# A change to a kernel

A Trainium2 kernel in raw Bass. Each change is traced through the code before it is run; then its result is given, and at the end why.

## The inputs

From the reference program:

~~~python
D_MODEL = 1024
BATCH = 1
SEQ = 512
DEPTH = 1
PLE_DIM = 256
M_HEADS = 4
M_HEAD_DIM = 128
M_WIDTH = M_HEADS * M_HEAD_DIM
M_CHUNK = 64
A_HEADS = 8
A_KV_GROUPS = 2
A_HEAD_DIM = 64
A_WIDTH = A_HEADS * A_HEAD_DIM
KV_WIDTH = A_KV_GROUPS * A_HEAD_DIM
CMP_BLOCK = 32
CMP_STRIDE = 16
CMP_HIDDEN = 128
SEL_BLOCK = 64
N_SELECT = 16
WINDOW = 512
A_Q_BLOCK = 32
ALIBI_MAX = 8.0
MIX_WIDTH = M_WIDTH + A_WIDTH
IN_WIDTH = 4 * M_WIDTH + 2 * M_HEADS + A_WIDTH + 6 * KV_WIDTH + 3 * A_HEADS
D_FF = 2048
CONV_WIDTH = 3
EPS = 1e-6
NEG = -1e30
BIG = 1e30
DEPTH_2 = 2
GRID_W = 64
N_META = 16
HEAD_DIM = 64
ATTN_HEADS = 8
ATTN_KV_HEADS = 2
ATTN_GROUP = ATTN_HEADS // ATTN_KV_HEADS
ATTN_WIDTH = ATTN_HEADS * HEAD_DIM
ATTN_KV_WIDTH = ATTN_KV_HEADS * HEAD_DIM
NA_HEADS = 8
NA_WIDTH = NA_HEADS * HEAD_DIM
NA_KH_MAX = 8
NA_KW = 16
Q_BLOCK = 128
ROPE_THETA = 10000.0
IN_COLS = ATTN_WIDTH * 2 + ATTN_KV_WIDTH * 2 + NA_WIDTH * 4 + D_MODEL * 2
_drawn_inputs = setup_inputs
def setup_inputs(seed=0):
    out = dict(first_inputs(seed))
    for name, value in second_inputs(seed + 1).items():
        if name != "x":
            out[name + "_2"] = value
    return out
def setup_inputs(seed=0):
    import zlib
    import numpy as np
    out = dict(_drawn_inputs(seed))
    spreads = {}
    factors = {'mlstm_norm_g': 3.014,
     'cmp_pos_k': 8.0,
     'cmp_pos_v': 8.0,
     'conv_b': 6.287,
     'ple_norm_g': 7.346,
     'norm_g_2': 6.982,
     'q_norm_g_2': 8.0,
     'k_norm_g_2': 8.0,
     'na_rpb_2': 8.0}
    for name, (base, spread) in spreads.items():
        noise = np.random.default_rng([zlib.crc32(name.encode()), seed]).standard_normal(out[name].shape)
        drawn = base * np.exp(spread * noise) if base else spread * noise
        out[name] = __import__('jax').numpy.asarray(drawn.astype(out[name].dtype))
    for name, factor in factors.items():
        out[name] = (out[name] * factor).astype(out[name].dtype)
    return out
~~~

## The kernel

This version passes the check below. Parts that the changes do not touch are left out, as marked.

~~~python
import math
from contextlib import ExitStack
import concourse.bass as bass
import numpy as np
from concourse import mybir
F32, F32R, BF16 = mybir.dt.float32, mybir.dt.float32r, mybir.dt.bfloat16
ALU, ACT, AX = mybir.AluOpType, mybir.ActivationFunctionType, mybir.AxisListType
P = 128
S, D = 512, 1024
KT, TT = D // P, S // P
EPS, NEG = 1e-6, -1e30
PLE, FF = 256, 2048
MH, MD = 4, 128
AH, AG, AD = 8, 2, 64
NH = 8
CB, CS, CH = 32, 16, 128
NC = (S - CB) // CS + 1
MW, AW, KW = MH * MD, AH * AD, AG * AD
# ... lines 19 to 24 left out
FOUR_ROWS = 4 * 4 * S
# ... lines 26 to 28 left out
GW, ROWS = 64, S // 64
# ... lines 30 to 34 left out
def constants():
# ... lines 36 to 68 left out
    cc, jj = (q // ROWS)[:, None], (np.arange(2 * P) // ROWS)[None, :]
# ... lines 70 to 82 left out
    at, out = 0, {}
# ... lines 84 to 87 left out
class Tally:
# ... lines 89 to 92 left out
    reduce_max = reduce_sum = tensor_tensor_scan = tensor_tensor_reduce = step
# ... lines 94 to 99 left out
    def wait_ge(self, sem, value):
        if self.passed.get(sem.name, 0) < value:
            self.e.wait_ge(sem, value)
            self.passed[sem.name] = value
    def close(self, stage):
        self.ends[stage] = self.latest
class Signal:
# ... lines 107 to 111 left out
    def __call__(self, *event):
        self.n += self.step
        assert not self.counted or self.value[event] == self.n, (self.sem.name, event)
        assert self.counted or event not in self.value, (self.sem.name, event)
# ... lines 116 to 119 left out
    def at(self, *event):
        return self.sem, self.value[event] if self.counted else self.value.get(event, self.step)
# ... lines 122 to 126 left out
    def at(self, *event):
        for s in self.signals:
            if s.has(*event):
                return s.at(*event)
        assert not self.signals[0].counted, event
        return self.signals[0].at(*event)
# ... lines 133 to 146 left out
def program(nc, A):
    ctx = ExitStack()
    with ctx:
        def semaphore(name):
            return ctx.enter_context(nc.semaphore(name))
        PE, AC, DV, PO, SP = queues = [Queue(e, n) for e, n in (
            (nc.tensor, "pe"), (nc.scalar, "act"), (nc.vector, "dve"), (nc.gpsimd, "pool"), (nc.sync, "sp"))]
# ... lines 154 to 168 left out
        def region(size):
            at = cursor[0]
            cursor[0] += size + (-size) % 64
            assert cursor[0] <= nc.sbuf_usable_end, (cursor[0], nc.sbuf_usable_end)
            return at
        def place(name, shape, dt, at):
            t = nc.alloc_sbuf_tensor_at(name, shape, dt, offset=at)
            n = 2 if dt == BF16 else 4
            return t, at + n * math.prod(shape[1:]) + (-n * math.prod(shape[1:])) % 64
# ... lines 178 to 180 left out
        X = fixed("x_feature_major", [P, KT, T2])
# ... lines 182 to 185 left out
        assert g_at == h_at + 2 * 4 * KT * T2
        G_hi, g_mid = place("g_hi", [P, KT, T2], F32R, g_at)
        G_lo, _ = place("g_lo", [P, KT, T2], F32R, g_mid)
        UNIT = 2048
        RING, AHEAD = 3, 2
        raw_at = [region(4 * UNIT) for _ in range(RING)]
# ... lines 192 to 196 left out
        ident, ones = fixed("identity", [P, P]), fixed("ones", [P, P])
# ... lines 198 to 201 left out
        kcT, vcn = fixed("kc", [P, 32]), fixed("vc", [32, KW])
# ... lines 203 to 205 left out
        work_at = cursor[0]
# ... lines 207 to 209 left out
        x_squares, _ = place("x_squares", [P, D], F32, work_at)
        R, R_END = cursor[0], nc.sbuf_usable_end
        bank = ctx.enter_context(nc.psum_tensor("bank", [P, 8, 512], F32))
        x_rows, _ = place("x_rows", [P, TT, D], F32, g_at)
        c = R
# ... lines 215 to 219 left out
        ag_rows, _ = place("branch_gate_rows", [P, S], F32, c)
# ... lines 221 to 223 left out
        assert c <= R_END, c
        row_1, pieces_1 = WT[:, :, TT - 1, 0:S // 2], [WT[:, i, TT - 1, 0:S // 2] for i in range(2)]
        gr = {n: g4[:, i, :] for i, n in enumerate(("f", "a", "b", "i", "m"))}
        c = g_at
        aqT, c = place("aq", [P, 4, S], F32, c)
        kvT, c = place("kv", [P, 4, S], F32, c)
        vs, c = place("vs", [P, 2, TT, KW], F32, c)
        ag, c = place("ag", [P, TT, 3 * AH], F32, c)
# ... lines 232 to 235 left out
        den, c = place("mlstm_den", [P, 4], F32, c)
        diag0, c = place("diag0", [P, 2, P], F32, c)
        msq_of, c = place("square_scratch", [P, P], F32, c)
        ndist, c = place("distance", [P, S], F32, c)
        cb, c = place("cmp_bias", [P, TT, AH * 32], F32, c)
        cv, c = place("cmp_valid", [P, TT, 32], F32, c)
        cw2, c = place("cmp_w2", [P, 2, 2 * AD], F32, c)
        assert c <= g_end, c - g_at
        vT, _ = place("v_features", [P, S], F32, work_at)
        c = work_at
        block, c = place("cmp_blocks", [P, CB, 2 * NC], F32, c)
        hid, c = place("cmp_hidden", [P, 4, 32], F32, c)
# ... lines 248 to 264 stand in the diff
        assert c <= R_END, (c, R_END)
        p_rows, c = place("p_rows", [P, TT, PLE], F32, nsa_at)
        meta, c = place("meta_rows", [META, D], F32, c)
        masks, after_masks = place("na_masks", [P, 3, 2 * P], F32, c)
        mask_at = R_END - 3 * 2 * 2 * P - 2 * P
        mask_at -= mask_at % 64
        maskb, c = place("na_mask16", [P, 3, 2 * P], BF16, mask_at)
        idb, _ = place("ident16", [P, P], BF16, c)
        c = R
        NB = 3
        conv, acc_, th = [None] * NB, [None] * NB, [None] * NB
# ... lines 276 to 281 left out
        assert c <= nsa_at
# ... lines 283 to 286 left out
        assert c <= mask_at
# ... lines 288 to 291 left out
        for l in range(2):
            y, L = Layer(), "ab"[l]
            layers.append(y)
            y.L, y.last, y.n_out = L, l == 1, S if l == 1 else T2
# ... lines 296 to 304 left out
            assert c <= (g_end if y.last else g_at)
            y.qT, c = place(f"q_{L}", [P, 4, T2], F32, R)
# ... lines 307 to 317 left out
            for n in range(2):
                y.pm[n], c = place(f"meta_probs{n}_{L}", [P, AH, META], F32, c)
                y.pmT[n], c = place(f"meta_probsT{n}_{L}", [P, P], F32, c)
# ... lines 321 to 328 left out
            assert c <= mask_at, (c, mask_at)
            c = work_at
            y.gpr, y.gpt = [None] * 3, [None] * 3
            for n in range(2):
                y.gpr[n], c = place(f"gqa_probs{n}_{L}", [P, S], F32, c)
                y.gpt[n], c = place(f"gqa_probsT{n}_{L}", [P, TT, P], F32, c)
            assert c <= R
            y.gpr[2], c = place(f"gqa_probs2_{L}", [P, S], F32, tail)
            y.gpt[2], gpt_end = place(f"gqa_probsT2_{L}", [P, TT, P], F32, c)
            y.bias, c = place(f"na_bias_{L}", [P, NH, 2 * P], F32, R)
            assert c <= R + 4 * 4 * T2
            y.ometa, _ = place(f"o_meta_{L}", [META, NH * AD], F32, work_at)
            c = work_at
            y.npr, y.npt = [None] * 4, [None] * 2
            for n in range(2):
                y.npr[n], c = place(f"na_probs{n}_{L}", [P, 2, 2 * P], F32, c)
# ... lines 345 to 361 left out
        def plan(w, k0, kts, cols):
            src = w.rearrange("(k p) n -> p k n", p=P)
# ... lines 364 to 379 left out
        for a, w1 in enumerate(("cmp_k_w1", "cmp_v_w1")):
            plan(w_in, 0, KT, head_pairs(Z_AQ, a))
            for k in range(2):
                src = A[w1].rearrange("(j d) n -> d j n", d=AD)[:, 16 * k:16 * k + 16, :]
# ... lines 384 to 389 left out
        for p_ in range(2):
# ... lines 391 to 424 left out
        def unit_view(t, u):
            _, kts, n, _ = units[u]
# ... lines 427 to 436 left out
        def ac_split():
            u = next_unit[AC]
            next_unit[AC] += 1
            if u < len(units) and units[u][3]:
                n = units[u][1] * units[u][2]
                AC.wait_ge(*unit_landed(u))
                AC.e.activation(whi[u % RING][:, 0:n], raw[u % RING][:, 0:n], ACT.Copy).then_inc(*w_high(u))
# ... lines 444 to 452 left out
        def sp_fetch(upto):
            while next_unit[SP] < min(upto, len(units)):
# ... lines 455 to 458 left out
                pieces, kts, n, _ = units[u]
                i = u % RING
                dst = unit_view(raw, u)
                for j, (at, width, src) in enumerate(pieces):
                    if at is None:
                        for h in range(2):
                            SP.e.dma_start(dst[64 * h:64 * h + 64, :, :], src).then_inc(*w_landed[i](u, h))
                    else:
                        SP.e.dma_start(dst[:, :, at:at + width], src).then_inc(*w_landed[i](u, j))
# ... lines 468 to 487 left out
        def pe_features(act, kts, w, cols, n, banks, freed=None):
# ... lines 489 to 507 left out
        def pe_bank(dense, *key):
            b, before = dense.take(*key)
            bank_of[key] = b
            if before:
                PE.wait_ge(*evac.at(*emptied_with.get(before, before)))
# ... lines 513 to 521 left out
        def ac_copy(dst, src, key, scale=None):
            how = {} if scale is None else {"scale": scale}
            AC.wait_ge(*product.at(*key))
            AC.e.activation(dst, src, ACT.Copy, **how).then_inc(*evac_a(*key))
        def dv_copy(dst, src, key, scale=None):
            DV.wait_ge(*product.at(*key))
            if scale is None:
                DV.e.tensor_copy(dst, src).then_inc(*evac_d(*key))
            else:
                DV.e.tensor_scalar(dst, src, scale, None, ALU.mult).then_inc(*evac_d(*key))
        def dv_scaled(dst, src, row, key, scale=None):
            DV.wait_ge(*product.at(*key))
            if scale is None:
                DV.e.tensor_tensor(dst, src, row, ALU.mult).then_inc(*evac_d(*key))
            else:
                DV.e.scalar_tensor_tensor(dst, src, scale, row, ALU.mult, ALU.mult).then_inc(*evac_d(*key))
# ... lines 538 to 546 left out
        def dv_scaled_steps(name, keys, dsts, n, row, scale=None):
# ... lines 548 to 561 left out
        def ac_tokens_steps(name, tiles, dst_of, scale_of, ready, func=None, cn=256):
            for t, (t0, tn) in enumerate(tiles):
                if t == len(tiles) - 1:
                    ac_split()
                dst, shape = dst_of(t)
                src = shape(bank[0:tn, bank_of[(*name, t)], 0:cn])
                AC.wait_ge(*ready())
                if func is not None:
                    AC.wait_ge(*product.at(*name, t))
                    AC.e.activation(dst, src, func, scale=scale_of(t)).then_inc(*evac_a(*name, t))
# ... lines 572 to 574 left out
        def dv_tokens_steps(name, tiles, dst_of, scale_of, ready, cn=256):
            for t, (t0, tn) in enumerate(tiles):
                if t == len(tiles) - 1:
                    dv_split()
                if t % 2:
                    dst, shape = dst_of(t)
# ... lines 581 to 597 left out
        def filled(items, fill, total, *stages_, apart=False):
            given = [0]
            def give(item):
                n = items.index(item) + 1
                while given[0] < total * n // len(items):
                    next(fill, None)
                    given[0] += 1
            def first(item):
                stages_[0](item)
                give(item)
            if apart:
                pipeline(items, stages_[0], give, *stages_[1:])
            else:
                pipeline(items, first, *stages_[1:])
            drain(fill)
# ... lines 613 to 634 left out
        def ac_high(name, k, n, gain, permuted=False):
            hi, _ = parts_of(name)
            if permuted:
                AC.e.activation(by_column(hi[:, k, 0:S]), by_row(X[:, k, 0:S]), ACT.Copy, scale=gain).then_inc(*h_high(name, k))
            else:
                AC.e.activation(hi[:, k, 0:n], X[:, k, 0:n], ACT.Copy, scale=gain).then_inc(*h_high(name, k))
# ... lines 641 to 649 left out
        def ac_residual_steps(name, n, gain=None, squares=False, acc_free=None):
            for k in range(KT):
# ... lines 652 to 655 left out
                if squares:
                    if k == 0:
                        if acc_free:
                            AC.wait_ge(*acc_free())
                        AC.e.activation(acc[:, 0:n], X[:, k, 0:n], ACT.Square).then_inc(*squared(name, k))
# ... lines 661 to 737 left out
        def sp_x_in():
            sp_table("ident", ident[:, :], ident_in)
            SP.e.dma_start(prm[:, :], A["params"][:, :]).then_inc(*small_in("params"))
            for t in range(TT):
                for f in range(2):
                    cols = slice(512 * f, 512 * f + 512)
# ... lines 744 to 753 left out
        def ac_x_in():
            def square(t):
                if t:
                    AC.wait_ge(*x_squared.at(t - 1))
                AC.e.activation(x_squares[:, :], x_rows[:, t, :], ACT.Square,
                                accum_out=var[:, 2, t:t + 1]).then_inc(*x_squared(t))
# ... lines 760 to 815 left out
        def sp_project1():
# ... lines 817 to 823 left out
            for n, w2 in enumerate(("cmp_k_w2", "cmp_v_w2")):
                for p_ in range(2):
                    SP.e.dma_start(cw2[:, n, p_ * AD:p_ * AD + AD], A[w2][:, :]).then_inc(*cw2_in(n, p_))
# ... lines 827 to 870 left out
        def ac_project1():
# ... lines 872 to 876 left out
            AC.e.activation(gr["f"], ag_rows[32:32 + MH, :], ACT.Identity,
                            bias=param("gate_b", 1, 1, slice(0, MH))).then_inc(*gate_in())
            AC.e.activation(ag_rows[64:96, :], ag_rows[64:96, :], ACT.Tanh, scale=0.5).then_inc(*gates_tanh())
            AC.wait_ge(*row_step.at("a"))
            AC.e.activation(gr["a"], gr["a"], ACT.Exp).then_inc(*row_exp("exp"))
            AC.wait_ge(*row_exp.at("exp"))
            AC.wait_ge(*ones_set.at())
            AC.e.activation(gr["a"], gr["a"], ACT.Ln, bias=ones[0:MH, 0:1]).then_inc(*row_exp("ln"))
            for a in range(2):
                drain(ac_splits(mq_keys(a)))
            AC.wait_ge(*evac_d.at("rows turned"))
            AC.e.activation(col4[:, 2, :, :], col4[:, 1, :, :], ACT.Exp, scale=-1.0).then_inc(*em_made())
# ... lines 889 to 892 left out
        def dv_project1():
# ... lines 894 to 920 left out
            DV.e.tensor_copy(col4[:, 0:2, :, :].rearrange("p a t h -> p (a t h)"),
                             bank[:, bank_of["rows turned",], 0:2 * TT * MH]).then_inc(*evac_d("rows turned"))
# ... lines 923 to 963 left out
        def ac_mlstm_steps():
            for h in range(MH + 1):
                for s in range(TT):
                    if h < MH:
                        n, d, w = h * TT + s, s % 2, S - s * P
                        if s == 0:
# ... lines 970 to 973 left out
                            AC.e.activation(negM[:, :], bank[:, bank_of["neg m", h], 0:S], ACT.Copy).then_inc(*evac_a("neg m", h))
# ... lines 975 to 982 left out
                    if h > 0:
# ... lines 984 to 987 left out
                        AC.e.activation(msq_of[:, :], mqT[:, h - 1, s * P:(s + 1) * P], ACT.Square,
                                        accum_out=msq[:, 0, s, h - 1:h]).then_inc(*hm_squared(n))
# ... lines 990 to 992 left out
        def dv_mlstm_steps():
            DV.wait_ge(*small_in.at("own_head"))
            DV.wait_ge(*tables_in.at("cvalid"))
            for h in range(MH + 1):
                for s in range(TT):
# ... lines 998 to 1010 left out
                    if h > 0:
# ... lines 1012 to 1020 left out
                        DV.e.reciprocal(den[:, 2:3], den[:, 1:2]).then_inc(*den_step(n, 2))
# ... lines 1022 to 1032 left out
            for t in range(TT):
# ... lines 1034 to 1036 left out
                DV.e.tensor_tensor(g, g, msq[:, 0, t, :].unsqueeze(2).broadcast_to([P, MH, MD]), ALU.mult).then_inc(*mo_made(t))
# ... lines 1038 to 1042 left out
        def pe_compress_steps():
            for n in range(2):
# ... lines 1045 to 1047 left out
                for p_ in range(2):
                    w1, _, u = pe_unit()
                    for j in range(16):
                        jj = 16 * p_ + j
                        ins = PE.e.matmul(bank[:, b, 0:2 * NC], w1[:, j, :], block[:, jj, :], start=jj == 0, stop=jj == CB - 1)
                    ins.then_inc(*product("hid", n, p_))
# ... lines 1054 to 1068 left out
        def ac_compress_steps():
            for n in range(2):
# ... lines 1071 to 1075 left out
                AC.e.activation(hx, bank[:, bank_of["hid", n, 1], 0:2 * NC].rearrange("p (g n) -> p g n", g=AG),
                                ACT.Copy).then_inc(*evac_a("hid", n, 1))
# ... lines 1078 to 1083 left out
                if n == 0:
                    AC.wait_ge(*cmp_zero.at("k"))
                    for g in range(AG):
                        rows = slice(g * AD, (g + 1) * AD)
# ... lines 1088 to 1092 left out
        def dv_compress_steps():
            for n in range(2):
# ... lines 1095 to 1100 left out
                for g in range(AG):
                    rows = slice(g * AD, (g + 1) * AD)
# ... lines 1103 to 1131 left out
        def pe_rest_steps():
# ... lines 1133 to 1137 left out
            for n in range(2):
# ... lines 1139 to 1148 left out
                b = pe_bank(dense_1, "vs", n)
                PE.wait_ge(*evac.at("vsw", n))
                for t in range(TT):
                    ins = PE.e.transpose(bank[:, b, t * P:(t + 1) * P], vT[:, t * P:(t + 1) * P], ident[:, :])
                ins.then_inc(*v_turned(n))
                yield
        def ac_rest_steps():
# ... lines 1156 to 1161 left out
            for n in range(2):
# ... lines 1163 to 1168 left out
                AC.e.activation(vs[:, n, :, :].rearrange("p t c -> p (t c)"), bank[:, bank_of["vs", n], :],
                                ACT.Copy).then_inc(*evac_a("vs", n))
                yield
        def dv_rest_steps():
# ... lines 1173 to 1177 left out
            yield from dv_scaled_steps("ln1", kv_keys, [kvT[:, j, :] for j in range(2)], S, row_1)
            compress = dv_compress_steps()
            yield from rest_order(compress, [dv_scaled_steps("ln1", aq_keys(a), [aqT[:, 2 * a + j, :] for j in range(2)], S, row_1,
                                                             scale=lambda j, a=a: qscale[:, 2 * a + j:2 * a + j + 1])
                                             for a in range(2)])
            for n in range(2):
                dv_scaled(halves(kvT[:, 2 + n, :]), halves(bank[:, bank_of["ksw", n], 0:S]), row_1, ("ksw", n))
# ... lines 1185 to 1195 left out
        def mlstm_with(steps, rest):
            for _ in steps:
                next(rest, None)
            drain(rest)
        def pe_mlstm():
            mlstm_with(pe_mlstm_steps(), pe_rest_steps())
            PE.close("mlstm")
        def ac_mlstm():
            mlstm_with(ac_mlstm_steps(), ac_rest_steps())
            AC.close("mlstm")
        def dv_mlstm():
            mlstm_with(dv_mlstm_steps(), dv_rest_steps())
            DV.close("mlstm")
        def po_mlstm():
            PO.wait_ge(*x_squared.at(TT - 1))
            PO.e.memset(block[:, :, :], 0.0).then_inc(*cmp_zero("block"))
# ... lines 1212 to 1378 stand in the diff
        def pe_mlstm_out_steps():
            for k in range(4):
                b = pe_bank(dense_n, "m feat", k)
                for t in range(TT):
                    ins = PE.e.transpose(bank[:, b, t * P:(t + 1) * P], mo[:, t, k * P:(k + 1) * P], ident[:, :])
                ins.then_inc(*product("m feat", k))
                yield
            yield from pe_residual_steps(dense_n, "mix m", h_of("m"), 4, S)
        def ac_mlstm_out_steps():
            for k in range(4):
                if k > 1:
                    AC.wait_ge(*h_high.at("m", k - 2))
                    AC.wait_ge(*h_low.at("m", k - 2))
                ac_copy(m_rows[k % 2][:, :], bank[:, bank_of["m feat", k], :], ("m feat", k), param("mnorm", k))
                AC.wait_ge(*evac_a.at("m feat", k))
                AC.e.activation(H_hi[:, k, 0:S], m_rows[k % 2][:, :], ACT.Copy).then_inc(*h_high("m", k))
                yield
            yield from ac_residual_steps("mix m", S)
        def dv_mlstm_out_steps():
            for k in range(4):
                yield
            yield from dv_residual_steps("mix m", S)
        def po_mlstm_out():
            for k in range(4):
                PO.wait_ge(*evac_a.at("m feat", k))
                PO.wait_ge(*h_high.at("m", k))
                PO.e.tensor_tensor(H_lo[:, k, 0:S], m_rows[k % 2][:, :], H_hi[:, k, 0:S].bitcast(F32),
# ... lines 1406 to 1420 stand in the diff
            po_mlstm_out()
            PO.close("nsa")
        A_in = G_hi[:, 0:4, :], G_lo[:, 0:4, :], lambda k: (h_high.at("a", k), h_low.at("a", k))
        def pe_mix_out():
            fence(PE, "nsa")
            for k in range(4):
                b = pe_bank(dense_n, "a", k)
                for t in range(TT):
                    ins = PE.e.transpose(bank[:, b, t * P:(t + 1) * P], a_rows[:, t, k * P:(k + 1) * P], ident[:, :])
                ins.then_inc(*product("a", k))
            for k in (2, 3):
# ... lines 1432 to 1435 left out
        def ac_mix_out():
            fence(AC, "nsa")
            for k in range(4):
                AC.wait_ge(*product.at("a", k))
                AC.e.activation(G_hi[:, k, 0:S], bank[:, bank_of["a", k], :], ACT.Copy).then_inc(*h_high("a", k))
# ... lines 1441 to 1455 left out
        def g_of(p_):
            return G_hi, G_lo, lambda k: (g_high.at(KT * p_ + k), g_low.at(KT * p_ + k))
        def sp_ffn():
# ... lines 1459 to 1462 left out
            for n, name in enumerate(("na_first", "na_inner", "na_last")):
                sp_table(name, masks[:, n, :], masks_in)
        def pe_ffn():
            for p_ in range(2):
                for c in range(KT * p_, KT * p_ + KT):
# ... lines 1468 to 1476 left out
                drain(pe_residual_steps(dense_6, "ple" if p_ else "half", g_of(p_), KT, S))
        def ac_ffn():
            fence(AC, "mix_out", [PE])
            ac_row("ln2", [row_2[:, :]])
            def conv_in(c):
# ... lines 1482 to 1486 left out
                AC.e.activation(acc_[n][:, :], conv[n][:, 2:S + 2], ACT.Identity, scale=param("conv_w", 32 + c),
                                bias=param("conv_b", c)).then_inc(*g_conv(c))
# ... lines 1489 to 1492 left out
            def high(c):
# ... lines 1494 to 1496 left out
                AC.e.activation(G_hi[:, c % KT, 0:S], th[c % NB][:, :], ACT.Copy).then_inc(*g_high(c))
            for p_ in range(2):
                first, last = KT * p_, KT * p_ + KT - 1
# ... lines 1500 to 1606 left out
        def ac_ple():
            ac_split()
            AC.wait_ge(*product.at("ple", KT - 1))
            for k in range(2):
                AC.wait_ge(*product.at("p", k))
                AC.e.activation(G_hi[:, k, 0:S], bank[:, bank_of["p", k], :], ACT.Copy).then_inc(*h_high("p", k))
            ac_row("ple", [row_2[:, :]])
            AC.wait_ge(*product.at("meta"))
            AC.e.activation(X[:, :, S:T2], bank[:, 7, 0:KT * META].rearrange("p (k m) -> p k m", k=KT),
                            ACT.Copy).then_inc(*evac_a("meta"))
# ... lines 1617 to 1629 left out
            def squares(k):
# ... lines 1631 to 1637 left out
                AC.e.activation(gained_[:, 0:S], X[:, k, 0:S], ACT.Square, scale=param("fin1", k)).then_inc(*ple_sq(k))
# ... lines 1639 to 1652 left out
        def dv_ple():
# ... lines 1654 to 1683 left out
            DV.e.reduce_sum(meta_sq[:, :], gain_sq[0][:, 0:KT * META].rearrange("p (k m) -> p m k", k=KT),
                            AX.X).then_inc(*meta_summed())
# ... lines 1686 to 1770 left out
        def pe_z_steps(l, half_):
            y, act = layers[l], h_of("norm_" + layers[l].L)
            for a in range(2):
                w = pe_unit()
                for jj in range(2):
                    key = ("z", l, half_, 2 * a + jj)
                    b = pe_bank(dense_l[l], *key)
                    pe_features(act, KT, w, [columns(jj * P)], y.n_out, [b]).then_inc(*product(*key))
# ... lines 1779 to 1951 left out
        def dv_queries(l, j):
            y = layers[l]
            dv_rope(l, j + 1, y.qT[:, j, :])
            if not y.last:
                DV.wait_ge(*q_squared.at(l, j + 1))
                DV.wait_ge(*own_zero.at(l))
                for g in range(2):
                    rows = slice(g * AD, (g + 1) * AD)
# ... lines 1960 to 1962 left out
            if j % 2:
                cols = slice(2 * j - 2, 2 * j + 2)
# ... lines 1965 to 1968 left out
        def po_queries(l, j):
            y = layers[l]
            if j % 2:
                cols = slice(2 * j - 2, 2 * j + 2)
# ... lines 1973 to 1988 left out
        def pe_qkv(l, fill):
            y = layers[l]
            before = dense_m[0] if l else dense_6
# ... lines 1992 to 2031 left out
        def ac_qkv(l, fill):
# ... lines 2033 to 2054 left out
            for g in range(2):
                rows = slice(g * AD, (g + 1) * AD)
                ins = AC.e.activation(y.k_own[rows, 0, g * META:(g + 1) * META], y.kT[rows, S:T2], ACT.Copy)
            ins.then_inc(*k_own_in(l, "a"))
            if not y.last:
                for j in range(4):
                    AC.wait_ge(*rope_step.at(l, j + 1, 3))
                for g in range(2):
                    rows = slice(g * AD, (g + 1) * AD)
# ... lines 2064 to 2159 left out
        def dv_meta_probs(l, ph, t, qn, scale=None):
# ... lines 2161 to 2189 left out
        def dv_tile_out(l, ph, t, qn, first, dst):
# ... lines 2191 to 2193 left out
            src = st[:, 3, :] if first else st[:, 5, :]
            if not first:
                DV.e.tensor_tensor(src, st[:, 2, :], st[:, 3, :], ALU.add).then_inc(*tile_step(l, ph, t, "sum"))
                DV.wait_ge(*tile_step.at(l, ph, t, "sum"))
            DV.e.reciprocal(src, src).then_inc(*tile_step(l, ph, t, "inverse"))
            DV.wait_ge(*tile_step.at(l, ph, t, "inverse"))
# ... lines 2200 to 2204 left out
            else:
                by_head = src.rearrange("p (j g) -> p g j", g=2)
                for g in range(2):
                    cols = slice(g * 4 * AD, (g + 1) * 4 * AD)
# ... lines 2209 to 2226 left out
        def pe_gqa(l, fill):
# ... lines 2228 to 2231 left out
            def score(item):
# ... lines 2233 to 2238 left out
                if x % 2 == 0:
                    if i:
                        PE.wait_ge(*g_exp.at(l, i - 1))
                    for g in range(2):
                        rows = slice(AD * g, AD * g + AD)
# ... lines 2244 to 2382 left out
        def ac_meta_queries(l):
# ... lines 2384 to 2389 left out
            AC.e.activation(y.gpr[n % 3][:, :], bank[:, 2, :], ACT.Exp, bias=st[:, 1, 0:1], scale=st[:, 0, 3:4],
                            accum_out=st[:, 2, 0:1])
            AC.e.activation(y.pm[0][:, 0, :], bank[:, 7, 0:META], ACT.Exp, bias=st[:, 1, 0:1], scale=st[:, 0, 3:4],
                            accum_out=st[:, 2, 1:2]).then_inc(*mq_exp(l))
# ... lines 2394 to 2398 left out
            for n in range(2):
                rows = slice(n * AD, (n + 1) * AD)
# ... lines 2401 to 2404 left out
        def dv_meta_queries(l):
            y, n = layers[l], AH * TT
            st, q_ = y.stat[:, 0, :, :], y.gpt[(n + 1) % 3]
# ... lines 2408 to 2417 left out
            DV.e.tensor_tensor(st[:, 2, 2:3], st[:, 2, 0:1], st[:, 2, 1:2], ALU.add).then_inc(*mq_step(l, "sum"))
# ... lines 2419 to 2909 left out
def kernel(**inputs):
# ... lines 2911 to 2922 left out
    cols = {
        "ln1": by_feature(f["ln1_g"]), "ln2": by_feature(f["ln2_g"]), "ple": by_feature(f["ple_norm_g"]),
        "fin1": by_feature(f["final_g"]), "conv_w": by_feature(f["conv_w"]), "conv_b": by_feature(f["conv_b"]),
        "mnorm": by_feature(f["mlstm_norm_g"]), "pe_k": twice(f["cmp_pos_k"][0].T), "pe_v": twice(f["cmp_pos_v"][0].T),
        "gate_b": gate_b, "norm_a": by_feature(f["norm_g_2"][0]), "norm_b": by_feature(f["norm_g_2"][1]),
        "fin2": by_feature(f["final_norm_g_2"]),
# ... lines 2929 to 2937 left out
    const_at, _ = offsets([(k, v.shape[1]) for k, v in tables.items()])
# ... lines 2939 to 2949 left out
    A = {k: nc.dram_tensor(k, v.shape, _mybir.dt.float32, kind="ExternalInput").ap() for k, v in arrays.items()}
    A["const_at"] = const_at
    A["out"] = nc.dram_tensor("out", (S, D), _mybir.dt.float32, kind="ExternalOutput").ap()
# ... lines 2953 to 2955 left out
~~~

## The check

Each version is built for the chip and then run in the instruction-level simulator with its race detector on. The run must end, and the outputs must be finite and agree with the reference within bounds. A version can fail by a data race, a semaphore race, a deadlock, NaN or inf, wrong values, a read of memory that it has not written, or a refusal by the build. The simulator fills memory that was never written with NaN and refuses most reads of bytes that still belong to an earlier tile.

## Change 1, to the kernel above

~~~diff
--- before.py
+++ after.py
@@ -248,17 +248,16 @@
         assert c <= R
         nsa_at = R + 3 * FOUR_ROWS + 4 * TT * MH * (MD + 1)
         a_rows, c = place("a_rows", [P, TT, AW], F32, R)
-        sc_s, pr_s, pt_s = [None] * 2, [None] * 3, [None] * 3
+        sc_s, pr_s, pt_s = ([[None] * 2 for _ in range(2)] for _ in range(3))
+        pr_at, pt_at, sc_at = c, R + 2 * FOUR_ROWS, work_at
         for n in range(2):
-            pr_s[n], c = place(f"probs{n}", [P, S], F32, c)
-            pt_s[n], c = place(f"probsT{n}", [P, TT, P], F32, c)
-        assert c <= R + 2 * FOUR_ROWS
-        nstat, c = place("softmax_stats", [P, 5, 3, AH], F32, nsa_at)
+            for g in range(2):
+                pr_s[n][g], pr_at = place(f"probs{n}_{g}", [P, S], F32, pr_at)
+                pt_s[n][g], pt_at = place(f"probsT{n}_{g}", [P, TT, P], F32, pt_at)
+                sc_s[n][g], sc_at = place(f"scores{n}_{g}", [P, S], F32, sc_at)
+        assert pr_at <= R + 2 * FOUR_ROWS and pt_at <= nsa_at - FOUR_ROWS and sc_at <= R
+        nstat, c = place("softmax_stats", [P, 6, 3, AH], F32, nsa_at)
         part, c = place("branch_part", [P, 512], F32, c)
-        for n in range(2):
-            sc_s[n], c = place(f"scores{n}", [P, S], F32, c)
-        pt_s[2], c = place("probsT2", [P, TT, P], F32, c)
-        pr_s[2], c = place("probs2", [P, S], F32, c)
         m_rows = [None, None]
         for n in range(2):
             m_rows[n], c = place(f"m_features{n}", [P, S], F32, c)
@@ -1212,167 +1211,167 @@
             PO.e.memset(kcT[:, :], 0.0).then_inc(*cmp_zero("k"))
             po_mlstm_root()
             PO.close("mlstm")
-        pair_order = [0, 4, 1, 5, 2, 6, 3, 7]
-        items_1 = [(t, br, h) for t in range(TT) for br in range(3) for h in ([0] if br == 0 else pair_order)]
-        slots_1 = [item for item in items_1 for _ in range(1 if item[1] else 2)]
-        slot_1, number_1 = {}, {item: i for i, item in enumerate(items_1)}
-        for i, item in enumerate(slots_1):
-            slot_1.setdefault(item, i)
+        per_bank = [4, 2, 1, 1]
+        units_n = [u for t in range(TT) for u in [(t, 0, 0)] + [(t, br, j) for br in (1, 2) for j in range(0, 4, per_bank[t])]]
+        number_n = {u: i for i, u in enumerate(units_n)}
         dense_n, dense_6 = ring(0, 1), ring(0, 1, 2, 3, 4, 5)
         n_scored, n_taken, n_soft = signal(PE, "n_scored"), signal(DV, "n_taken"), signal(DV, "n_soft")
         n_exp, n_turned = signal(AC, "n_exp"), signal(PE, "n_turned")
         n_flip_a, n_flip_d = signal(AC, "n_flip_a"), signal(DV, "n_flip_d")
         n_flip = Either(n_flip_a, n_flip_d)
         n_valued, n_stat, n_out = signal(PE, "n_valued"), signal(DV, "n_stat"), signal(DV, "n_out")
+        def heads_of(unit):
+            t, br, j0 = unit
+            return [(jj, g, 4 * g + j0 + jj) for jj in range(per_bank[t]) for g in range(2)]
+        def is_last(unit):
+            t, br, j0 = unit
+            return br == 0 or j0 + per_bank[t] == 4
         def qk_rows(h):
             return slice(AD * (h // 4), AD * (h // 4) + AD)
-        def pe_nsa_score(item):
-            t, br, h = item
-            s, n = slot_1[item], (t + 1) * P
-            for i in ((s, s + 1) if br == 0 else (s,)):
-                if i > 1:
-                    PE.wait_ge(*n_taken.at(*slots_1[i - 2]))
+        def pe_nsa_score(unit):
+            t, br, j0 = unit
+            i, n = number_n[unit], (t + 1) * P
+            if i:
+                before = units_n[i - 1]
+                PE.wait_ge(*n_taken.at(before[0], before[1], heads_of(before)[-1][2] if before[1] else 0))
             if br == 0:
-                for x in range(AH):
-                    ins = PE.e.matmul(bank[:, 2 + (s + x // 4) % 2, x % 4 * 32:x % 4 * 32 + NC + 1],
+                for x in (0, 4, 1, 5, 2, 6, 3, 7):
+                    ins = PE.e.matmul(bank[:, 2 + x // 4, x % 4 * 32:x % 4 * 32 + NC + 1],
                                       aqT[qk_rows(x), x % 4, t * P:(t + 1) * P], kcT[qk_rows(x), 0:NC + 1],
                                       start=True, stop=True)
             else:
-                ins = PE.e.matmul(bank[:, 2 + s % 2, 0:n], aqT[qk_rows(h), h % 4, t * P:(t + 1) * P],
-                                  kvT[qk_rows(h), 1 + br, 0:n], start=True, stop=True)
-            ins.then_inc(*n_scored(*item))
-        def dv_scores_free(i):
+                for jj, g, h in heads_of(unit):
+                    ins = PE.e.matmul(bank[:, 2 + g, jj * n:(jj + 1) * n], aqT[qk_rows(h), h % 4, t * P:(t + 1) * P],
+                                      kvT[qk_rows(h), 1 + br, 0:n], start=True, stop=True)
+            ins.then_inc(*n_scored(*unit))
+        def exp_of(unit):
+            return n_exp.at(unit[0], unit[1], heads_of(unit)[-1][2] if unit[1] else 0)
+        def dv_nsa_score(unit):
+            t, br, j0 = unit
+            i, n = number_n[unit], (t + 1) * P
+            sc = sc_s[i % 2]
             if i > 1:
-                before = items_1[i - 2]
-                if before[1] == 0:
-                    DV.wait_ge(*n_soft.at("p", before[0]))
-                else:
-                    DV.wait_ge(*n_exp.at(*before))
-        def dv_nsa_score(item):
-            t, br, h = item
-            s, i, n = slot_1[item], number_1[item], (t + 1) * P
-            s_ = sc_s[i % 2]
-            dv_scores_free(i)
-            DV.wait_ge(*n_scored.at(*item))
-            if t:
-                DV.wait_ge(*n_stat.at(t - 1, br, "inverse"))
+                before = units_n[i - 2]
+                DV.wait_ge(*(exp_of(before) if before[1] else n_soft.at("p", before[0])))
+            DV.wait_ge(*n_scored.at(*unit))
+            if t > 1:
+                DV.wait_ge(*n_stat.at(t - 2, br, "inverse"))
             if br:
-                DV.e.tensor_tensor_reduce(s_[:, 0:n], bank[:, 2 + s % 2, 0:n], ndist[:, S - n:S], -2.0 ** -(h + 1), 3e38,
-                                          ALU.add, ALU.min, nstat[:, 0, br, h:h + 1]).then_inc(*n_taken(*item))
+                for jj, g, h in heads_of(unit):
+                    cols = slice(jj * n, (jj + 1) * n)
+                    DV.e.tensor_tensor_reduce(sc[g][:, cols], bank[:, 2 + g, cols], ndist[:, S - n:S], -2.0 ** -(h + 1), 3e38,
+                                              ALU.add, ALU.min, nstat[:, t % 2, br, h:h + 1]).then_inc(*n_taken(t, br, h))
                 return
             for x in range(AH):
-                ins = DV.e.scalar_tensor_tensor(s_[:, 32 * x:32 * x + 32],
-                                                bank[:, 2 + (s + x // 4) % 2, x % 4 * 32:x % 4 * 32 + 32],
+                ins = DV.e.scalar_tensor_tensor(sc[0][:, 32 * x:32 * x + 32], bank[:, 2 + x // 4, x % 4 * 32:x % 4 * 32 + 32],
                                                 2.0 ** -(x + 1), cb[:, t, 32 * x:32 * x + 32], ALU.mult, ALU.add)
-            ins.then_inc(*n_taken(*item))
-            s3 = s_[:, 0:256].rearrange("p (h n) -> p h n", h=AH)
-            DV.wait_ge(*n_taken.at(*item))
-            DV.e.reduce_max(nstat[:, 0, 0, :], s3, AX.X).then_inc(*n_soft("max", t))
+            ins.then_inc(*n_taken(t, 0, 0))
+            s3 = sc[0][:, 0:256].rearrange("p (h n) -> p h n", h=AH)
+            DV.wait_ge(*n_taken.at(t, 0, 0))
+            DV.e.reduce_max(nstat[:, t % 2, 0, :], s3, AX.X).then_inc(*n_soft("max", t))
             DV.wait_ge(*n_soft.at("max", t))
-            DV.e.tensor_tensor(s3, s3, nstat[:, 0, 0, :].unsqueeze(2).broadcast_to([P, AH, 32]),
+            DV.e.tensor_tensor(s3, s3, nstat[:, t % 2, 0, :].unsqueeze(2).broadcast_to([P, AH, 32]),
                                ALU.subtract).then_inc(*n_soft("less", t))
-            p3 = pr_s[i % 3][:, 0:256].rearrange("p (h n) -> p h n", h=AH)
-            if i > 2:
-                DV.wait_ge(*n_turned.at(slot_1[items_1[i - 2]] - 1))
-            DV.wait_ge(*n_exp.at(*item))
-            DV.e.reduce_sum(nstat[:, 1, 0, :], s3, AX.X).then_inc(*n_soft("sum", t))
+            p3 = pr_s[i % 2][0][:, 0:256].rearrange("p (h n) -> p h n", h=AH)
+            if i > 1:
+                DV.wait_ge(*n_turned.at(i - 2, 0))
+            DV.wait_ge(*n_exp.at(t, 0, 0))
+            DV.e.reduce_sum(nstat[:, 2 + t % 2, 0, :], s3, AX.X).then_inc(*n_soft("sum", t))
             DV.e.tensor_tensor(p3, s3, cv[:, t, :].unsqueeze(1).broadcast_to([P, AH, 32]), ALU.mult).then_inc(*n_soft("p", t))
-        def ac_nsa_score(item):
-            t, br, h = item
-            i, n = number_1[item], (t + 1) * P
-            s_ = sc_s[i % 2]
+        def ac_nsa_score(unit):
+            t, br, j0 = unit
+            i, n = number_n[unit], (t + 1) * P
+            sc = sc_s[i % 2]
             if br == 0:
                 AC.wait_ge(*n_soft.at("less", t))
-                AC.e.activation(s_[:, 0:256], s_[:, 0:256], ACT.Exp).then_inc(*n_exp(*item))
+                AC.e.activation(sc[0][:, 0:256], sc[0][:, 0:256], ACT.Exp).then_inc(*n_exp(t, 0, 0))
                 return
-            if i > 2:
-                AC.wait_ge(*n_turned.at(slot_1[items_1[i - 2]] - 1))
-            AC.wait_ge(*n_taken.at(*item))
-            AC.e.activation(pr_s[i % 3][:, 0:n], s_[:, 0:n], ACT.Exp, bias=nstat[:, 0, br, h:h + 1], scale=-1.0,
-                            accum_out=nstat[:, 1, br, h:h + 1]).then_inc(*n_exp(*item))
-        def pe_nsa_turn(item):
-            t, br, h = item
-            s, p_ = slot_1[item], pr_s[number_1[item] % 3]
-            if br == 0:
-                PE.wait_ge(*n_soft.at("p", t))
-                for g in range(2):
-                    if s + g > 1:
-                        PE.wait_ge(*n_flip.at(s + g - 2))
+            for jj, g, h in heads_of(unit):
+                cols = slice(jj * n, (jj + 1) * n)
+                if i > 1:
+                    AC.wait_ge(*n_turned.at(i - 2, g))
+                AC.wait_ge(*n_taken.at(t, br, h))
+                AC.e.activation(pr_s[i % 2][g][:, cols], sc[g][:, cols], ACT.Exp, bias=nstat[:, t % 2, br, h:h + 1], scale=-1.0,
+                                accum_out=nstat[:, 2 + t % 2, br, h:h + 1]).then_inc(*n_exp(t, br, h))
+        def pe_nsa_turn(unit):
+            t, br, j0 = unit
+            i = number_n[unit]
+            pr = pr_s[i % 2]
+            for g in range(2):
+                if i:
+                    PE.wait_ge(*n_flip.at(i - 1, g))
+                if br == 0:
+                    PE.wait_ge(*n_soft.at("p", t))
                     for x in range(4):
-                        ins = PE.e.transpose(bank[0:32, 4 + (s + g) % 2, x * P:(x + 1) * P],
-                                             p_[:, (4 * g + x) * 32:(4 * g + x + 1) * 32], ident[:, :])
-                    ins.then_inc(*n_turned(s + g))
-                return
-            if s > 1:
-                PE.wait_ge(*n_flip.at(s - 2))
-            PE.wait_ge(*n_exp.at(*item))
-            for k in range(t + 1):
-                ins = PE.e.transpose(bank[:, 4 + s % 2, k * P:(k + 1) * P], p_[:, k * P:(k + 1) * P], ident[:, :])
-            ins.then_inc(*n_turned(s))
-        def ac_nsa_turn(item):
-            t, br, h = item
-            for s in ((slot_1[item], slot_1[item] + 1) if br == 0 else (slot_1[item],)):
-                if br and h % 2:
-                    return
-                q_ = pt_s[s % 3]
-                if s > 2:
-                    AC.wait_ge(*n_valued.at(s - 3))
-                AC.wait_ge(*n_turned.at(s))
+                        ins = PE.e.transpose(bank[0:32, 4 + g, x * P:(x + 1) * P], pr[0][:, (4 * g + x) * 32:(4 * g + x + 1) * 32],
+                                             ident[:, :])
+                else:
+                    for jj in range(per_bank[t]):
+                        PE.wait_ge(*n_exp.at(t, br, 4 * g + j0 + jj))
+                        for k in range(t + 1):
+                            cols = slice((jj * (t + 1) + k) * P, (jj * (t + 1) + k + 1) * P)
+                            ins = PE.e.transpose(bank[:, 4 + g, cols], pr[g][:, cols], ident[:, :])
+                ins.then_inc(*n_turned(i, g))
+        def flip(unit, g):
+            t, br, j0 = unit
+            n = per_bank[t] * (t + 1) if br else TT
+            rows = slice(0, P if br else NC)
+            return pt_s[number_n[unit] % 2][g][rows, 0:n, :].rearrange("p t q -> p (t q)"), bank[rows, 4 + g, 0:n * P]
+        def ac_nsa_turn(unit):
+            i = number_n[unit]
+            dst, src = flip(unit, 0)
+            if i > 1:
+                AC.wait_ge(*n_valued.at(i - 2))
+            AC.wait_ge(*n_turned.at(i, 0))
+            AC.e.activation(dst, src, ACT.Copy).then_inc(*n_flip_a(i, 0))
+        def dv_nsa_turn(unit):
+            i = number_n[unit]
+            dst, src = flip(unit, 1)
+            if i > 1:
+                DV.wait_ge(*n_valued.at(i - 2))
+            DV.wait_ge(*n_turned.at(i, 1))
+            DV.e.tensor_copy(dst, src).then_inc(*n_flip_d(i, 1))
+        def pe_nsa_value(unit):
+            t, br, j0 = unit
+            i, o = number_n[unit], 3 * t + br
+            pt = pt_s[i % 2]
+            if j0 == 0 and o > 1:
+                PE.wait_ge(*n_out.at(*divmod(o - 2, 3), "out"))
+            for g in range(2):
+                PE.wait_ge(*n_flip.at(i, g))
                 if br == 0:
-                    ins = AC.e.activation(q_[0:NC, :, :].rearrange("p t q -> p (t q)"), bank[0:NC, 4 + s % 2, :], ACT.Copy)
+                    for x in range(4):
+                        ins = PE.e.matmul(bank[:, 6 + o % 2, (4 * g + x) * AD:(4 * g + x + 1) * AD], pt[g][0:NC, x, :],
+                                          vcn[0:NC, g * AD:(g + 1) * AD], start=True, stop=True)
                 else:
-                    ins = AC.e.activation(q_[:, 0:t + 1, :].rearrange("p t q -> p (t q)"), bank[:, 4 + s % 2, 0:(t + 1) * P],
-                                          ACT.Copy)
-                ins.then_inc(*n_flip_a(s))
-        def dv_nsa_turn(item):
-            t, br, h = item
-            s = slot_1[item]
-            if br and h % 2:
-                if s > 2:
-                    DV.wait_ge(*n_valued.at(s - 3))
-                DV.wait_ge(*n_turned.at(s))
-                DV.e.tensor_copy(pt_s[s % 3][:, 0:t + 1, :].rearrange("p t q -> p (t q)"),
-                                 bank[:, 4 + s % 2, 0:(t + 1) * P]).then_inc(*n_flip_d(s))
-        def pe_nsa_value(item):
-            t, br, h = item
-            s, o = slot_1[item], 3 * t + br
-            if h == 0 and o > 1:
-                PE.wait_ge(*n_out.at(*divmod(o - 2, 3), "out"))
-            if br == 0:
-                for g in range(2):
-                    PE.wait_ge(*n_flip.at(s + g))
-                    for x in range(4):
-                        ins = PE.e.matmul(bank[:, 6 + o % 2, (4 * g + x) * AD:(4 * g + x + 1) * AD], pt_s[(s + g) % 3][0:NC, x, :],
-                                          vcn[0:NC, g * AD:(g + 1) * AD], start=True, stop=True)
-                    ins.then_inc(*n_valued(s + g))
-                return
-            PE.wait_ge(*n_flip.at(s))
-            for k in range(t + 1):
-                ins = PE.e.matmul(bank[:, 6 + o % 2, h * AD:(h + 1) * AD], pt_s[s % 3][:, k, :],
-                                  vs[:, br - 1, k, (h // 4) * AD:(h // 4 + 1) * AD], start=k == 0, stop=k == t)
-            ins.then_inc(*n_valued(s))
-        def ac_nsa_value(item):
-            t, br, h = item
-            if br == 0 or h == pair_order[-1]:
+                    for jj in range(per_bank[t]):
+                        h = 4 * g + j0 + jj
+                        for k in range(t + 1):
+                            ins = PE.e.matmul(bank[:, 6 + o % 2, h * AD:(h + 1) * AD], pt[g][:, jj * (t + 1) + k, :],
+                                              vs[:, br - 1, k, g * AD:(g + 1) * AD], start=k == 0, stop=k == t)
+            ins.then_inc(*n_valued(i))
+        def ac_nsa_value(unit):
+            t, br, j0 = unit
+            if is_last(unit):
                 AC.wait_ge(*n_stat.at(t, br, "inverse"))
-        def dv_nsa_value(item):
-            t, br, h = item
-            s, o = slot_1[item], 3 * t + br
-            if br and h != pair_order[-1]:
+        def dv_nsa_value(unit):
+            t, br, j0 = unit
+            i, o = number_n[unit], 3 * t + br
+            if not is_last(unit):
                 return
             if br == 0:
                 DV.wait_ge(*n_soft.at("sum", t))
             else:
-                DV.wait_ge(*n_exp.at(*item))
-            DV.e.reciprocal(nstat[:, 2, br, :], nstat[:, 1, br, :]).then_inc(*n_stat(t, br, "inverse"))
+                DV.wait_ge(*exp_of(unit))
+            DV.e.reciprocal(nstat[:, 4 + t % 2, br, :], nstat[:, 2 + t % 2, br, :]).then_inc(*n_stat(t, br, "inverse"))
             DV.wait_ge(*n_stat.at(t, br, "inverse"))
-            DV.e.tensor_tensor(nstat[:, 2, br, :], nstat[:, 2, br, :], ag[:, t, :].rearrange("p (h b) -> p b h", b=3)[:, br, :],
+            DV.e.tensor_tensor(nstat[:, 4 + t % 2, br, :], nstat[:, 4 + t % 2, br, :], ag[:, t, :].rearrange("p (h b) -> p b h", b=3)[:, br, :],
                                ALU.mult).then_inc(*n_stat(t, br, "gated"))
             DV.wait_ge(*n_stat.at(t, br, "gated"))
-            DV.wait_ge(*n_valued.at(s + 1 if br == 0 else s))
+            DV.wait_ge(*n_valued.at(i))
             dst = a_rows[:, t, :] if br == 0 else part[:, :]
             DV.e.tensor_tensor(dst.rearrange("p (h d) -> p h d", h=AH), bank[:, 6 + o % 2, :].rearrange("p (h d) -> p h d", h=AH),
-                               nstat[:, 2, br, :].unsqueeze(2).broadcast_to([P, AH, AD]), ALU.mult).then_inc(*n_out(t, br, "out"))
+                               nstat[:, 4 + t % 2, br, :].unsqueeze(2).broadcast_to([P, AH, AD]), ALU.mult).then_inc(*n_out(t, br, "out"))
             if br:
                 DV.wait_ge(*n_out.at(t, br, "out"))
                 DV.e.tensor_tensor(a_rows[:, t, :], a_rows[:, t, :], part[:, :], ALU.add).then_inc(*n_out(t, br, "added"))
@@ -1406,15 +1405,15 @@
                                    ALU.subtract).then_inc(*h_low_p("m", k))
         def pe_nsa():
             fence(PE, "mlstm")
-            filled(items_1, pe_mlstm_out_steps(), 12, pe_nsa_score, pe_nsa_turn, pe_nsa_value, apart=True)
+            filled(units_n, pe_mlstm_out_steps(), 12, pe_nsa_score, pe_nsa_turn, pe_nsa_value, apart=True)
             PE.close("nsa")
         def ac_nsa():
             fence(AC, "mlstm")
-            filled(items_1, ac_mlstm_out_steps(), 12, ac_nsa_score, ac_nsa_turn, ac_nsa_value, apart=True)
+            filled(units_n, ac_mlstm_out_steps(), 12, ac_nsa_score, ac_nsa_turn, ac_nsa_value, apart=True)
             AC.close("nsa")
         def dv_nsa():
             fence(DV, "mlstm")
-            filled(items_1, dv_mlstm_out_steps(), 12, dv_nsa_score, dv_nsa_turn, dv_nsa_value, apart=True)
+            filled(units_n, dv_mlstm_out_steps(), 12, dv_nsa_score, dv_nsa_turn, dv_nsa_value, apart=True)
             DV.close("nsa")
         def po_nsa():
             fence(PO, "mlstm")
~~~

### Trace

1. Hunks in order.
- Hunk 1, placement: `pr_s`, `pt_s`, `sc_s` become `[2][2]` arrays (parity, group g). Probabilities start after `a_rows`, transposed ones at `R + 2 * FOUR_ROWS`, scores at `work_at`. `nstat` grows from 5 to 6 rows. Third copies go.
- Hunk 2, schedule: `units_n` replaces `items_1`; a unit of branch 1 or 2 carries `per_bank[t]` heads of each group.
- Hunk 2, scores: banks 2+g, `n_scored` per unit, `n_taken` per head, `nstat` by `t % 2`.
- Hunk 2, exp: `n_exp` per head, writes `pr_s[i % 2][g]`, waits `n_turned(i-2, g)`.
- Hunk 2, turn: banks 4+g, `n_turned(i, g)`; group 0 is flipped on ACT, group 1 on DVE.
- Hunk 2, value: banks 6+o%2, `n_valued(i)`, then `n_stat` and `n_out`.
- Hunk 3: the three `filled` calls take `units_n`.

2. Placement. `FOUR_ROWS` is 8192 bytes. `a_rows` is 4·512·4 = 8192, so the four `pr` tiles of 2048 end at R+16384, which equals the assert's bound. The four `pt` tiles end at R+24576. `nsa_at - FOUR_ROWS` is R + 24576 + 8256 − 8192 = R+24640, so the assert holds. The four `scores` need 8192 from `work_at`; two `gqa_probs` and two `gqa_probsT` tiles (also 8192) already satisfy `assert c <= R` from the same start. Total space above `nsa_at` shrinks. `block` and `hid` share the score bytes, and their printed uses are in the mlstm stage, before `fence(..., "mlstm")`. What lies under `pt` before the fence is in lines left out.

3. Units. Per t there are 3, 5, 9, 9 units, 26 in all. Index 0 = (0,0,0), 1 = (0,1,0), 2 = (0,2,0), 3 = (1,0,0), 4 = (1,1,0), 5 = (1,1,2), 8 = (2,0,0), 17 = (3,0,0), 25 = (3,2,3). `per_bank[t]*(t+1)*128` gives 512, 512, 384, 512 columns: never more than one bank.

4. Scores. Could two row tiles meet in one bank? Heads 0-3 use partitions 0-63 and bank 2; heads 4-7 use 64-127 and bank 3. The compressed branch splits by `x // 4` in the same way. Reuse: unit i waits for the last `n_taken` of unit i-1. For unit 5 that is head 5 of unit 4, after all reads of both banks. `n_taken(t,0,0)` sits on the last of eight reads. Closed.

5. Are the scores overwritten early? `sc_s[i % 2]` is written by DVE after `exp_of(units_n[i-2])`, the last head's exp, or after `n_soft("p", t)`, which follows both reads of `sc[0]` by DVE. Closed.

6. Statistics. For t=2 the row `nstat[:, 0, br]` is rewritten after `n_stat.at(0, br, "inverse")`, and that reciprocal came after the last exp of t=0. Row `2 + t % 2` is written by ACT after `n_taken`, hence after the same wait. Row `4 + t % 2` was last read by the t-2 output; later waits on `n_out` cover it. Highest row is 5 of 6. Closed.

7. Turn banks. `n_flip.at(i - 1, g)` comes before bank 4+g is rewritten; group 0 is answered by `n_flip_a(i, 0)`, group 1 by `n_flip_d(i, 1)`. `pt_s[i % 2][g]` is rewritten after `n_valued.at(i - 2)`, which follows every matmul of unit i-2. In the compressed branch only rows 0:NC are flipped and read. Closed.

8. Value groups. Do `start=True` matmuls in one bank hurt each other? Each head runs k = 0..t without a break, so a later bit clear meets only finished sums. The Trainium skill's PSUM page says only bits are cleared, not data. `n_out.at(o-2)` guards bank 6+o%2. Closed.

9. Who else reads `pr_s[i % 2][0]`? For a compressed unit the transposes are
`pr[0][:, (4 * g + x) * 32:(4 * g + x + 1) * 32]` for g = 0 and g = 1 alike. Both groups read `pr[0]`: g=0 columns 0:128, g=1 columns 128:256. `n_turned(i, 0)` fires after the first four; before the next four PE may still stand at `PE.wait_ge(*n_flip.at(i - 1, 1))`. Two units later ACT does
`AC.wait_ge(*n_turned.at(i - 2, g))` and writes `pr_s[i % 2][g][:, cols]`, beginning with jj=0, g=0. Does g=0's count cover the g=1 reads? Counts per unit are 2i+1 and 2i+2, so it does not.

10. By hand, unit 2, t=0: the first write is `pr_s[0][0][:, 0:128]`, after `n_turned` ≥ 1. The outstanding reads of unit 0 are columns 128:256, so they are disjoint. The next head is g=1 and waits for `n_turned(0, 1)` = 2, after which jj=1 is safe. No clash here.

11. Unit 5 = (1,1,2), n=256: ACT waits `n_turned.at(3, 0)` = 7 and `n_taken(1, 1, 2)`, then writes `pr_s[1][0][:, 0:256]`. Unit 3 is (1,0,0); its g=1 transposes read `pr_s[1][0][:, 128:256]` and are counted only by `n_turned(3, 1)` = 8. The ranges overlap. Unit 10 after unit 8 writes 0:384, and unit 19 after unit 17 writes 0:512, with the same overlap.

12. Does another chain order them? `n_taken(1,1,2)` follows `n_scored` of unit 5 and `n_soft("p", 1)`. The latter precedes unit 3's transposes. `n_scored` of unit 5 would help only if PE issued turn(3) before score(5). The body of `pipeline` is left out, but the stage list is `stages_[0], give, *stages_[1:]`. With each tick running score(T), give(T-1), turn(T-2), value(T-3), score(5) is issued before turn(3). The removed code's wait for the turn of item i-3 before ACT wrote `pr_s[i % 3]` fits that order: with turns issued ahead of scores, `n_taken(i)` would already imply it. On that order, DVE's own wait on `n_turned(3, 1)` stands in `dv_nsa_turn` of unit 3, after its score of unit 5, so it adds no edge before `n_taken`. ACT's earlier turn waits reach only unit 2. Nothing printed orders the write after the g=1 reads.

13. Does DVE's own write have the same gap? For a compressed unit DVE waits `n_turned.at(i - 2, 0)` and writes `pr_s[i % 2][0]`; unit i-2 is then br ≥ 1, where `pr[0]` is read only by g=0. Closed.

14. Deadlock. In tick T, ACT's score now needs PE's turn(T-2), which stands after PE's `give(T-1)`. The fill takes 12 steps over 26 units, one at units 1, 3, 5, 7, 9 and so on. `pe_bank(dense_n, "m feat", k)` waits for the evacuation two keys back, issued by ACT at an earlier `give`. PE turn needs flip(T-3), from tick T-1. No printed cycle. The residual steps' inner lines are left out.

15. Weighing. Placement, banks, statistics and printed waits hold. The fault is that `n_turned(i-2, 0)` is taken as permission to overwrite `pr[0]`, although a compressed unit's group 1 still reads it. It is first met at unit 5, columns 128:256 of `probs1_0`, PE read against ACT write. The one reservation is the unseen stage order in `pipeline`. The forecast is a data race in SBUF.

Verdict before the run: it fails with a data race (chance of passing: 12 in 100).

### Result

The version failed with a data race.

~~~text
RaceCondition: Single-core race (core 0)
WRITE(probs1_0_115) without proper synchronization with prior op READ(probs1_0_115) which is PE instruction #1115, but this WRITE is only synchronized with PE instructions through #1114.
Prior Instruction I-1524 :  PE Matmult wait:S[n_flip_d]>=3 out=[dt.float32@bank_set+2560:[[4096, 32], [1, 128]]] in=[dt.float32@identity_64_set:[[128, 128], [1, 128]], dt.float32@probs1_0_115_set+128:[[512, 128], [1, 32]]] start_tensor_calc=True stop_tensor_calc=True is_transpose=True tile_size=(128, 32) tile_position=(0, 0) 
Current Instruction I-10892 : ACT Activation wait:S[n_taken]>=23 out=[dt.float32@probs1_0_115_set:[[512, 128], [1, 256]], dt.float32@softmax_stats_121_set+82:[[144, 128], [1, 1]]] in=[dt.float32@scores1_0_117_set:[[512, 128], [1, 256]], dt.float32@softmax_stats_121_set+34:[[144, 128], [1, 1]], -1, 0] func=ActivationFunctionType.Exp  update:S[n_exp]++1
~~~

## Trying a fix

Steps 9 and 11 found this: PE #1115 is unit 3's first group 1 transpose of `probs1_0`, from column 128 into bank 5. ACT's write for unit 5, head 2, after `n_taken` 23, is ordered only through #1114. Head 0's side must wait for both turns.

~~~diff
--- before.py
+++ after.py
@@ -1290,5 +1290,5 @@
                 cols = slice(jj * n, (jj + 1) * n)
                 if i > 1:
-                    AC.wait_ge(*n_turned.at(i - 2, g))
+                    AC.wait_ge(*n_turned.at(i - 2, g if units_n[i - 2][1] else 1))
                 AC.wait_ge(*n_taken.at(t, br, h))
                 AC.e.activation(pr_s[i % 2][g][:, cols], sc[g][:, cols], ACT.Exp, bias=nstat[:, t % 2, br, h:h + 1], scale=-1.0,
~~~

After a compressed unit, ACT now waits for `n_turned(i - 2, 1)` before its first write, so all eight transposes have read `pr[0]`. Units 2, 5, 10 and 19 are covered. ACT already took this wait one head later; it needs only the DVE flip of unit i-3, so no cycle appears. No count or space changes. The main risk is a hidden fault: `m_rows` and the scores moved under tiles whose later loads rest on left-out fences. Chance of passing: 83 in 100.

The patched version passed the check.

The pass confirms that the added wait orders unit 5's write and leaves no deadlock; the patched version was not run on a chip. The patch cures the fault. At unit 2 it orders more than is needed, since that unit's first write misses columns 128:256. "Head 0's side" should read group 0's. "needs only the DVE flip" is false: PE also waits there for `n_soft("p")` and ACT's flip, as before.

## Why change 1 failed

A write must be ordered after every earlier read of the bytes it overwrites; the message names one, PE #1115, that ACT's write does not follow. Before the change, ACT waited for `slot_1[items_1[i - 2]] - 1`, the last slot of item i-3, so a compressed item's second half was counted too. A chip could give wrong values: the Trainium skill's architecture page calls unsynchronized engine access to one memory a real hazard. If the write came first, exponentials would replace compressed probabilities of heads 4 to 7 before they are transposed.

The trace in hindsight. The forecast was right. Step 9 decided it by asking who else reads `pr[0]`, and step 11 named the unit, counts and tile.

Step 14 is false in "one at units 1, 3, 5, 7, 9": `12 * n // 26` first rises at n = 3, 5, 7, 9, 11, so units 2, 4, 6, 8, 10. Step 5 is false in "both reads of `sc[0]` by DVE": four DVE instructions read it, and the one signalling "p" is the last. Step 6 is incomplete in "Row `2 + t % 2` is written by ACT": for branch 0 the writer is DVE's `reduce_sum`, which stands after the same wait in DVE's order.

Step 12 rested on a guessed stage order, as `pipeline` is left out. Its argument from the removed wait does not hold: on the guessed order turn(i-3) is issued in the tick before score(i), so `n_taken(i)` would already imply it there too, and the wait does not tell the two orders apart. The message confirms that no other edge orders this pair. The pass of the patched version settles step 14's deadlock doubt for the simulator.

To carry over. When a buffer and its completion count are split per group, check every branch in which one group's buffer is read by both groups: the next writer must be ordered after every read of the bytes it overwrites, and its own group's count may not cover the other group's reads.
